# A change to a kernel

A Trainium2 kernel in raw Bass. Each change is traced through the code before it is run; then its result is given, and at the end why.

## The inputs

From the reference program:

~~~python
D_MODEL = 2048
BATCH = 1
SEQ = 256
DEPTH = 1
CHUNK = 64
PLE_DIM = 256
DN_HEADS = 16
DN_HEAD_DIM = 128
DN_WIDTH = DN_HEADS * DN_HEAD_DIM
SHORT_CONV = 4
CONV_CH = D_MODEL
CONV_KERNEL = 31
N_BRANCHES = 2
EPS = 1e-6
IN_SIZES = (3 * DN_WIDTH,
            DN_WIDTH,
            DN_HEADS,
            DN_HEADS,
            2 * CONV_CH,
            CONV_CH,
            N_BRANCHES * D_MODEL)
IN_COLS = sum(IN_SIZES)
N_HEADS = 16
QK_NOPE_DIM = 128
ROPE_DIM = 64
V_HEAD_DIM = 128
Q_LORA_RANK = 512
KV_LORA_RANK = 512
MLA_WIDTH = N_HEADS * V_HEAD_DIM
CONV_WIDTH = D_MODEL
CONV_K = 3
ROPE_THETA = 10000.0
RMS_EPS = 1e-6
BLOCK_Q = 128
IN_SPLIT = [
    Q_LORA_RANK,
    KV_LORA_RANK,
    ROPE_DIM,
    MLA_WIDTH,
    CONV_WIDTH,
    CONV_WIDTH,
    CONV_WIDTH,
    CONV_WIDTH,
    D_MODEL,
    D_MODEL,
]
IN_TOTAL = sum(IN_SPLIT)
_drawn_inputs = setup_inputs
def setup_inputs(seed=0):
    out = dict(first_inputs(seed))
    for name, value in second_inputs(seed + 1).items():
        if name != "x":
            out[name + "_2"] = value
    return out
def setup_inputs(seed=0):
    import zlib
    import numpy as np
    out = dict(_drawn_inputs(seed))
    spreads = {}
    factors = {'b_gate': 8.0,
     'b_dw': 2.892,
     'ln_b': 6.536,
     'pre_norm_g_2': 2.822,
     'q_a_norm_g_2': 8.0,
     'kv_a_norm_g_2': 8.0,
     'post_norm_g_2': 5.432}
    for name, (base, spread) in spreads.items():
        noise = np.random.default_rng([zlib.crc32(name.encode()), seed]).standard_normal(out[name].shape)
        drawn = base * np.exp(spread * noise) if base else spread * noise
        out[name] = __import__('jax').numpy.asarray(drawn.astype(out[name].dtype))
    for name, factor in factors.items():
        out[name] = (out[name] * factor).astype(out[name].dtype)
    return out
~~~

## The kernel

This version passes the check below. Parts that the changes do not touch are left out, as marked.

~~~python
from contextlib import ExitStack
import concourse.bass as bass
from concourse import mybir
ALU = mybir.AluOpType
ACT = mybir.ActivationFunctionType
AX = mybir.AxisListType
F32 = mybir.dt.float32
F32R = mybir.dt.float32r
I32 = mybir.dt.int32
P = 128
TOK = 256
TT = TOK // P
D = 2048
KT = D // P
NB = 512
NJ = D // NB
# ... lines 17 to 27 left out
HEADS, DK = 16, 128
SEQ_CHUNK = 64
GH = 4
TURNS = [h for m in range(GH // 2) for h in (m, m + GH // 2)]
TAPS = 31
LEVELS = 5
NCH = TOK // SEQ_CHUNK
# ... lines 35 to 40 stand in the diff
TURNS_FC = TURNS_YA + NJ - 1
TURNS_YC = TURNS_FC + 2 * NJ
MTR_YA, MTR_ATTN, MTR_Y = 0, 1, 1 + NJ
# ... lines 44 to 137 left out
    for name, iters, chunks, blocks in order:
# ... lines 139 to 145 left out
def scan_rows(n):
    rows, other = CHUNK_ROWS[n % 2], CHUNK_ROWS[1 - n % 2]
    return rows, [rows if h < GH // 2 else other for h in range(GH)]
# ... lines 149 to 152 left out
class Chain:
    def __init__(self, eng, sem):
        self.eng, self.sem, self.n = eng, sem, 0
    def inc(self, ins):
        ins.then_inc(self.sem, 1)
        self.n += 1
    def wait(self, lag=0):
        if self.n > lag:
            self.eng.wait_ge(self.sem, self.n - lag)
    def link(self, ins):
        self.inc(ins)
        self.wait()
    def step(self):
        self.eng.sem_inc(self.sem, 1)
        self.n += 1
        self.wait()
# ... lines 169 to 173 left out
def build_layer(nc, t, out):
# ... lines 175 to 177 left out
    def sem(name):
        if name not in sems:
            sems[name] = ctx.enter_context(nc.semaphore(name))
        return sems[name]
    def sb(name, shape, dt=F32, stack=ctx):
        return stack.enter_context(nc.sbuf_tensor(name, shape, dt))
# ... lines 184 to 203 left out
    with ctx:
        ident = sb("ident", [P, P])
        tri_incl = sb("tri_incl", [P, P])
# ... lines 207 to 213 stand in the diff
        pc = sb("pc", [P, KT, N_ROWS])
        pc2 = sb("pc2", [P, N_ROWS2])
        lnh = sb("lnh", [P, KT, 2])
        neg_half = sb("neg_half", [P, 1])
        beta = sb("beta", [P, TT, HEADS])
        qbeta = sb("qbeta", [P, TT, HEADS])
        glog = sb("glog", [P, TT, HEADS])
        egc = sb("egc", [P, TT, HEADS])
        egcT = sb("egcT", [P, TT * HEADS])
        kend = sb("kend", [P, TT, HEADS])
        egl = sb("egl", [P, TT, 2, HEADS])
        cos_t, sin_t = sb("cos_t", [P, TT, ROPE // 2]), sb("sin_t", [P, TT, ROPE // 2])
        stat = sb("stat", [P, 64])
        def to_row(name):
            gap = -nc.sbuf_base % ROW_BYTES
            if gap:
                sb(name, [P, gap // 4])
        to_row("pad_small")
        raw = sb("raw", [P, RAW, CHUNK])
        w_hi = sb("w_hi", [P, HL, HALF], F32R)
        w_lo = sb("w_lo", [P, HL, HALF], F32R)
        r1h, r1l = sb("r1h", [P, KT, TOK], F32R), sb("r1l", [P, KT, TOK], F32R)
        arena_at = nc.sbuf_base
        assert arena_at % ROW_BYTES == 0 and OWN_BYTES % ROW_BYTES == 0
        with ExitStack() as st:
            s1 = lambda n, shape, dt=F32: sb(n, shape, dt, st)
# ... lines 240 to 242 left out
            u = s1("u", [P, TT, NB])
            gtA, gtB = s1("gtA", [P, TT, NB]), s1("gtB", [P, TT, NB])
            bgt = s1("bgt", [P, 2, NB])
# ... lines 246 to 253 stand in the diff
            ba_const = s1("ba_const", [P, 2, HEADS])
            rope_f = s1("rope_f", [P, 6, TT, ROPE // 2])
            pos_i = s1("pos_i", [P, TT], I32)
# ... lines 257 to 260 left out
            with ExitStack() as st2:
                xt = sb("xt", [P, TT, D], F32, st2)
                crow = sb("crow", [P, SLOTS, P], F32, st2)
# ... lines 264 to 269 left out
            rows = s1("rows", [P, TOK])
            rdiag = s1("rdiag", [P, TT, P])
        with ExitStack() as st:
            s1 = lambda n, shape, dt=F32: sb(n, shape, dt, st)
# ... lines 274 to 288 left out
            otok, qdT = s1("otok", [P, TT, GH, P]), s1("qdT", [P, GH, TOK])
            decT, xs, bf, uinv, tinv = [s1(n, [P, TT, GH, SEQ_CHUNK]) for n in ("decT", "xs", "bf", "uinv", "tinv")]
            qkT = s1("qkT", [P, TT, GH, SEQ_CHUNK])
# ... lines 292 to 297 stand in the diff
            assert nc.sbuf_base <= arena_at + 4 * 4 * 1024 + 64
        tail_at = delta_at + 2 * KT * TOK * 4
        with ExitStack() as st:
            s1 = lambda n, shape, dt=F32: sb(n, shape, dt, st)
# ... lines 302 to 310 left out
        with ExitStack() as st:
            s1 = lambda n, shape, dt=F32: sb(n, shape, dt, st)
# ... lines 313 to 336 left out
        with ExitStack() as st:
            s1 = lambda n, shape, dt=F32: sb(n, shape, dt, st)
# ... lines 339 to 349 left out
        X = ctx.enter_context(nc.psum_tensor("aux", [P, 4, NB], F32))
# ... lines 351 to 353 left out
        def used(ph, hl, i=0):
# ... lines 355 to 359 left out
        def _(sp):
            def load(ph, cl, src, i=0, shape=None):
# ... lines 362 to 369 left out
                sp.dma_start(dst, src).then_inc(landed[k % RAW], 16)
# ... lines 371 to 376 left out
            def rows(src):
                return src.rearrange("r (k c) -> (r k) c", c=P)
            def place(r, n):
                slot, at = divmod(r * KT, P)
                return crow[at:at + n * KT, slot]
            for r, name in ((R_GPRE, "g_pre"), (R_LNG, "ln_g"), (R_LNB, "ln_b")):
                sp.dma_start(place(r, 1), rows(t[name])).then_inc(sem("gains_rows_landed"), 16)
            sp.dma_start(place(R_GPRE2, 1), rows(t["pre_norm_g_2"].rearrange("(a n) -> a n", a=1))).then_inc(sem("gains_rows_landed"), 16)
            sp.dma_start(place(R_CW2, TAPS2), rows(t["conv_w_2"])).then_inc(sem("gains_rows_landed"), 16)
# ... lines 386 to 389 left out
            sp.dma_start(place(R_BDW, 1), rows(t["b_dw"])).then_inc(sem("rows_landed"), 16)
# ... lines 391 to 421 left out
            with sp.Fori(0, NJ) as i:
# ... lines 423 to 427 left out
                for n, col in enumerate((C2_CG, C2_CIN, C2_ZC, C2_BG)):
# ... lines 429 to 439 left out
            for x in range(TT):
                for j in range(NJ):
                    js = slice(j * NB, (j + 1) * NB)
# ... lines 443 to 446 left out
        def _(pool):
            c = Chain(pool, sem("pool_order"))
            g = nc.gpsimd
            c.link(g.memset(ident[:], 0.0))
            c.link(g.affine_select(out=ident[:], in_=ident[:], compare_op=ALU.not_equal, fill=1.0, base=0,
# ... lines 452 to 454 left out
            def rsqrt(dst, src, scale, ready, value, post=None, half=None, square=None):
                pool.wait_ge(ready, value)
                n = src.shape[-1]
                c.link(g.tensor_scalar(dst, src, scale, EPS, ALU.mult, ALU.add))
                c.link(g.tensor_tensor(dst, dst, neg_half[:, 0:1].to_broadcast([P, n]), ALU.pow))
                if post is not None:
                    c.link(g.tensor_scalar(dst, dst, post, None, ALU.mult))
                if half is not None:
# ... lines 463 to 471 left out
            for m in (same, tri_incl, strict_lo):
                c.link(g.memset(m[:], 1.0))
                v = m[:].rearrange("p (b s) -> p b s", s=SEQ_CHUNK)
                c.link(g.affine_select(out=v, in_=v, compare_op=ALU.is_ge, fill=0.0, base=0,
                                       pattern=[[-SEQ_CHUNK, P // SEQ_CHUNK], [0, SEQ_CHUNK]], channel_multiplier=1))
                c.link(g.affine_select(out=v, in_=v, compare_op=ALU.is_ge, fill=0.0, base=SEQ_CHUNK - 1,
                                       pattern=[[SEQ_CHUNK, P // SEQ_CHUNK], [0, SEQ_CHUNK]], channel_multiplier=-1))
# ... lines 479 to 483 left out
            for n in range(2):
                c.link(g.memset(half_ones[n * SEQ_CHUNK:(n + 1) * SEQ_CHUNK, n, :], 1.0))
            c.link(g.memset(ones_mean[:], 1.0 / D))
# ... lines 487 to 493 stand in the diff
                c.link(g.affine_select(out=v, in_=v, compare_op=ALU.is_ge, fill=0.0, base=-s // 2,
                                       pattern=[[-s, P // s], [0, s]], channel_multiplier=1))
                c.link(g.affine_select(out=v, in_=v, compare_op=ALU.is_ge, fill=0.0, base=s - 1,
                                       pattern=[[s, P // s], [0, s]], channel_multiplier=-1))
            v = m1u_wide.rearrange("p (b s) -> p b s", s=2)
# ... lines 499 to 508 stand in the diff
                for q in range(P // TURN):
                    pool.dma_start(land[q * TURN:(q + 1) * TURN].rearrange("p (m c) -> p m c", c=P),
                                   src[:, q * P:(q + 1) * P].rearrange("(m t) c -> t m c", t=TURN)).then_inc(landed, 16)
            def turn(src, land, n):
                pool.dma_start(tok(turn_dram), src).then_inc(sem("turn_out"), 16)
# ... lines 514 to 551 left out
            def ln_out(q):
                pool.wait_ge(sem("ln_lo"), q + 1)
                for n, tile in ((0, luh), (1, lul)):
                    pool.dma_start(uT_dram[n, q], tile[:].rearrange("p a b -> p (a b)")).then_inc(sem("uT_out"), 16)
            def inverse_norm(i, dst, src, n):
                pool.wait_ge(sem("qk_square"), i * 2 + (n + 1))
                c.step()
                c.link(g.tensor_scalar(dcol[:, src], dcol[:, src], 0.25, EPS, ALU.mult, ALU.add))
                c.link(g.tensor_tensor(dcol[:, dst], dcol[:, src], neg_half[:, 0:1].to_broadcast([P, TT, GH]), ALU.pow))
# ... lines 561 to 599 left out
            def reload(src, dst, ph, i, q):
                pool.wait_ge(w_used, used(ph, ph.hn - 7 + 2 * q, i))
                for n, r in enumerate(dst):
                    pool.dma_start(r[:, CT * q:CT * (q + 1), :].rearrange("p a b -> p (a b)"), src[n, q]).then_inc(sem(f"operand_landed{q}"), 16)
# ... lines 604 to 611 left out
            pool.wait_ge(sem("uT_out"), 32 * NJ)
# ... lines 613 to 634 left out
            pool.wait_ge(sem("uT_out"), 32 * NJ)
# ... lines 636 to 641 left out
            def load_gate(kind, j, n):
                src = gate_dram[kind, bass.ds(j, 1)].rearrange("a p n -> p (a n)")
                pool.dma_start(gth[n].rearrange("p t n -> p (t n)"), src).then_inc(sem(f"tile_landed{n}"), 16)
# ... lines 645 to 738 left out
        def _(act):
            c = Chain(act, sem("act_order"))
            A = nc.scalar.activation
            def split(h, i=0, hn=0, kn=0):
# ... lines 743 to 747 left out
                nc.scalar.copy(w_hi[:, h % HL, 0:n], raw[:, k % RAW, x * HALF:x * HALF + n]).then_inc(hi_ready, 1)
            def ahead(ph, hl, i=0):
                split(ph.h0 + hl + LEAD, i, ph.hn, ph.kn)
            def sig(ins, name, value):
                ins.then_inc(sem(name), 1)
                act.wait_ge(sem(name), value)
# ... lines 754 to 758 left out
            def stationary_hi(dst, kt, bank, scale_col, tr_sem, tr_value, hi_sem, hi_value):
                act.wait_ge(tr_sem, tr_value)
                c.inc(A(dst[:, kt], X[:, bank, 0:TOK], ACT.Copy, scale=scale_col[0]))
                sig(A(dst[:, kt + 1], X[:, bank, TOK:2 * TOK], ACT.Copy, scale=scale_col[1]), hi_sem, hi_value)
# ... lines 763 to 883 left out
            def own(ph, hl, i, first):
                for n, (evac, _, pad, (_, conv_end), silu, back) in enumerate(OWN_FIRST if first else OWN):
                    if hl == back + 1 and n < 2:
# ... lines 887 to 898 left out
                        c.wait()
                for n, (evac, _, pad, (_, conv_end), silu, back) in enumerate(OWN_FIRST if first else OWN):
                    if hl == evac:
# ... lines 902 to 906 left out
                        for x in range(TT):
                            nc.scalar.copy(praw[:, x], acc[:, n % 2, x]).then_inc(acc_free[n % 2], 1)
                    if hl == pad and first:
# ... lines 910 to 912 left out
                        c.inc(nc.scalar.copy(cpad[:, 0:2, SHORT - 1:], X[:, b].rearrange("p (a b) -> p a b", a=2)))
                        sig(nc.scalar.copy(cpad[:, 2:4, SHORT - 1:], X[:, b + 1].rearrange("p (a b) -> p a b", a=2)),
# ... lines 915 to 921 left out
            def first_taps(hl):
                for n, (_, _, _, (conv, _), _, _) in enumerate(OWN_FIRST):
# ... lines 924 to 936 left out
            def delta(hl, dv):
# ... lines 938 to 944 left out
                if hl in (12, 14):
# ... lines 946 to 949 left out
                        ins = A(vb[:, x, h], X[:, 1, h * DK:(h + 1) * DK], ACT.Copy, scale=dcol[:, 6, x, h:h + 1])
                        if h < GH - 1:
                            c.inc(ins)
# ... lines 953 to 959 stand in the diff
                        sig(nc.scalar.copy(us[:, x].rearrange("p h d -> p (h d)"), X[:, x]), "u_ready", dv(2, x + 1))
                    for n, r in enumerate(CHUNK_ROWS):
                        act.wait_ge(sem("uw_done"), dv(4, TT + n + 1))
                        sig(nc.scalar.copy(wT[:, :, :, r].rearrange("p t h i -> p (t h) i"), X[:, 2 + n].rearrange("p (m i) -> p m i", i=SEQ_CHUNK)),
                            "w_ready", dv(2, n + 1))
                if hl in (18, 20, 22, 24):
                    n = (hl - 18) // 2
                    x, (rows, out_rows) = n // 2, scan_rows(n)
                    act.wait_ge(sem("o_done"), dv(4, n + 1))
                    for h in (0, GH // 2):
                        ins = nc.scalar.copy(otok[rows, x, h:h + GH // 2].rearrange("p h d -> p (h d)"), X[out_rows[h], 1, h * DK:(h + GH // 2) * DK])
# ... lines 971 to 973 left out
                    c.wait()
# ... lines 975 to 1008 left out
            for hl in range(ph.hn):
# ... lines 1010 to 1023 left out
                if hl in LN_HI:
                    q = LN_HI.index(hl)
                    act.wait_ge(sem("ln_out"), q + 1)
                    if q:
                        act.wait_ge(sem("uT_out"), 32 * q)
# ... lines 1029 to 1033 left out
            act.wait_ge(sem("uT_out"), 32 * NJ)
# ... lines 1035 to 1096 left out
            def projected(n):
# ... lines 1098 to 1100 left out
                c.wait()
                for x in range(TT):
                    nc.scalar.copy(e[:, x, 2 * n * NB:(2 * n + 1) * NB], acc[:, n, x]).then_inc(acc_free[n], 1)
# ... lines 1104 to 1186 left out
            def heads_evac(dst, bl, i, n=NB):
                act.wait_ge(w_used, used(ph, 2 * bl + 1, i))
                for x in range(TT):
                    nc.scalar.copy(dst(x), acc[:, bl % 2, x, 0:n]).then_inc(acc_free[bl % 2], 1)
# ... lines 1191 to 1194 left out
            for i in range(ph.iters):
                for hl in range(ph.hn):
# ... lines 1197 to 1209 left out
                    if hl == 14:
                        act.wait_ge(sem("smax_ready"), i + 1)
                        for h in range(GH):
                            for x, at in ((0, slice(0, P)), (1, slice(P, SCORES))):
                                keys = sc[:, h, at].rearrange("p (n q i) -> p q n i", q=P // TURN, i=TURN)
                                blocks = slice(h * 3 + at.start // P, h * 3 + at.stop // P)
# ... lines 1216 to 1254 left out
            for hl in range(ph.hn):
                ahead(ph, hl)
                if at_block(hl, 7) is not None and hl < ph.hn - 1:
# ... lines 1258 to 1262 left out
            for hl in range(ph.hn):
# ... lines 1264 to 1267 left out
                if at_block(hl, 0) is not None:
                    out_block(at_block(hl, 0))
            for x in range(TT):
                js = slice((NJ - 1) * NB, NJ * NB)
# ... lines 1272 to 1275 left out
                c.link(nc.scalar.copy(outst[:, x, js], acc[:, 1, x]))
                A(thz[:, x], outst[:, x, js], ACT.Square, accum_out=stat[:, 51 + NJ * (x + 1):52 + NJ * (x + 1)]).then_inc(acc_free[1], 1)
        @block.vector
        def _(dve):
            c = Chain(dve, sem("dve_order"))
            V = nc.vector
            TC2 = TT * GH
            def sig(ins, name, value):
                ins.then_inc(sem(name), 1)
                dve.wait_ge(sem(name), value)
            def split(h, i=0, hn=0):
# ... lines 1287 to 1290 left out
                V.tensor_tensor(w_lo[:, h % HL, 0:n], raw[:, k % RAW, x * HALF:x * HALF + n],
                                w_hi[:, h % HL, 0:n].bitcast(F32), ALU.subtract).then_inc(lo_ready, 1)
# ... lines 1293 to 1296 left out
            def rep(ap, n):
                return ap.unsqueeze(1).to_broadcast([P, n, ap.shape[1]])
            th = lambda tile: tile[:].rearrange("p t h d -> p (t h) d")
# ... lines 1300 to 1302 left out
                dve.wait_ge(sem("turn_landed"), TURN_LANDED * n)
                return blocks_turned(dst, land)
            def blocks_turned(dst, land):
# ... lines 1306 to 1311 stand in the diff
                    V.scalar_tensor_tensor(dst(x), tanh(x), 1.0, acc[:, s, x], ALU.add, ALU.mult).then_inc(acc_free[s], 1)
                dve.wait_ge(acc_free[s], free)
            dve.sem_inc(lo_ready, LO_CREDIT)
            c.inc(V.memset(upad[:, :, 0:TAPS - 1], 0.0))
            c.wait()
# ... lines 1317 to 1357 left out
            def stationary_lo(hi, lo, kt, src, gain, ready, value):
                dve.wait_ge(sem(ready), value)
                for a in range(2):
                    ins = V.scalar_tensor_tensor(lo[:, kt + a], src[:, a * TOK:(a + 1) * TOK], gain(kt + a),
                                                 hi[:, kt + a].bitcast(F32), ALU.mult, ALU.subtract)
# ... lines 1363 to 1414 left out
            def tap(k, cur, src, w, out):
                c.wait(tap.apart - 1)
# ... lines 1417 to 1446 left out
            with dve.Fori(0, ph.iters) as i:
# ... lines 1448 to 1460 left out
                c.wait()
# ... lines 1462 to 1487 left out
            def ln_centered(q):
                dve.wait_ge(sem("rows_ready"), 2)
                V.tensor_tensor(q4(y, q), q4(y, q), row4, ALU.subtract).then_inc(sem("ln_centered"), 1)
# ... lines 1491 to 1496 left out
            for hl in range(ph.hn):
# ... lines 1498 to 1503 left out
                if 16 + hl == 44:
                    c.wait()
# ... lines 1506 to 1510 left out
            def short_conv(hl, n, conv, conv_end, value, tap0):
# ... lines 1512 to 1516 left out
                for k, h in steps[len(steps) * (hl - conv) // m:len(steps) * (hl - conv + 1) // m]:
                    c.wait(GH - 1)
# ... lines 1519 to 1523 left out
                if hl == conv_end:
                    c.wait()
                    dve.sem_inc(sem("conv4_done"), 1)
            def own(ph, hl, i, tap0=0):
# ... lines 1528 to 1534 left out
                for n, (_, _, pad, (conv, conv_end), silu, back) in enumerate(OWN_FIRST if tap0 else OWN):
# ... lines 1536 to 1547 left out
                if hl == 31:
                    dve.wait_ge(sem("decay_cols"), i + 1)
                    sig(V.tensor_tensor(th(gm), rep(tri_c[:], TC2), over(col(7), SEQ_CHUNK), ALU.mult), "gm_ready", i + 1)
# ... lines 1551 to 1553 left out
            def delta(hl, dv):
# ... lines 1555 to 1557 left out
                if hl == 2:
                    dve.wait_ge(sem("cols_ready"), dv(1, 1))
                    c.inc(V.tensor_tensor(th(kbe), th(ktok), over(col(4), DK), ALU.mult))
                if hl == 2:
                    sig(V.tensor_tensor(th(ke), th(ktok), over(col(5), DK), ALU.mult), "k_scaled", dv(1, 1))
                    c.wait()
                if hl == 3:
                    dve.wait_ge(sem("B_done"), dv(1, 1))
                    dve.wait_ge(sem("decT_ready"), dv(1, 1))
# ... lines 1567 to 1573 stand in the diff
                    sig(V.tensor_tensor(th(qkT), chunks(1), th(decT), ALU.mult), "qkT_ready", dv(1, 1))
                for l in range(LEVELS):
# ... lines 1576 to 1584 stand in the diff
                        s = 4 << l
# ... lines 1586 to 1600 stand in the diff
                    short_conv(hl, 2, *V_CONV, dv(3, 3), 0)
                def v_silu(x):
                    dve.wait_ge(sem("cth_ready"), dv(3, 3))
                    at = slice(x * P, (x + 1) * P)
                    v = flat(cth).rearrange("p (h n) -> p h n", h=GH)[:, :, at]
                    sig(V.scalar_tensor_tensor(v, v, 1.0, cy[:, :, at], ALU.add, ALU.mult), "v_ready", dv(2, x + 1))
                if hl in (10, 11):
                    v_silu(hl - 10)
                for n in range(NCH):
                    x, (rows, out_rows) = n // 2, scan_rows(n)
                    if hl == 17 + 2 * n and n:
                        dve.wait_ge(sem("scan_done"), dv(SCAN, 2 * n))
                        for h in (0, GH // 2):
                            v = us[rows, x, h:h + GH // 2].rearrange("p h d -> p (h d)")
                            ins = V.tensor_tensor(v, v, X[out_rows[h], 0, h * DK:(h + GH // 2) * DK], ALU.subtract)
# ... lines 1616 to 1618 left out
                        c.wait()
                    if hl == 18 + 2 * n and n < NCH - 1:
# ... lines 1621 to 1623 left out
                        else:
# ... lines 1625 to 1630 left out
                            c.wait()
                if hl == 25:
                    dve.wait_ge(sem("o_sq"), dv(2, 1))
                    sig(V.tensor_reduce(col(11), th(osq), AX.X, ALU.add), "o_square", dv(1, 1))
                if hl == 28:
                    dve.wait_ge(sem("o_sq"), dv(2, 2))
                    sig(V.tensor_tensor(th(otok), th(otok), th(sz), ALU.mult), "o_gated", dv(1, 1))
                if hl == 30:
                    for q in range(2):
                        dve.wait_ge(sem("oT_hi"), dv(2, q + 1))
                        sig(V.scalar_tensor_tensor(ol[:, 2 * q:2 * q + 2], X[:, q].rearrange("p (a b) -> p a b", a=2), pc2[:, R2_DN:R2_DN + 1],
                                                   oh[:, 2 * q:2 * q + 2].bitcast(F32), ALU.mult, ALU.subtract), "oT_lo", dv(2, q + 1))
# ... lines 1643 to 1646 left out
            for hl in range(ph.hn):
# ... lines 1648 to 1660 left out
                if hl == 4:
                    dve.wait_ge(sem("rstd_ready"), RSTD_LN)
                    for x in range(TT):
                        c.inc(V.tensor_scalar(rdiag[:, x], ident[:], var[:, x:x + 1], float(D), ALU.mult, ALU.mult))
                    c.wait()
# ... lines 1666 to 1674 left out
                    sig(V.scalar_tensor_tensor(q4(y, q), q4(szT, q), 0.25, q4(y, q), ALU.mult, ALU.mult), "ln_out", q + 1)
                if hl in LN_LO:
                    q = LN_LO.index(hl)
# ... lines 1678 to 1683 stand in the diff
                for hl in range(ph.hn):
                    ahead(ph, hl, i)
                    delta(hl, dv)
# ... lines 1687 to 1707 left out
            def merged_lo(hi, lo, j, base):
                for q in range(2):
                    dve.wait_ge(sem("m_hi"), 2 * (base + j) + q + 1)
                    kt = slice(CT * j + 2 * q, CT * j + 2 * q + 2)
                    sig(V.scalar_tensor_tensor(lo[:, kt], X[:, q].rearrange("p (a b) -> p a b", a=2), 0.5,
                                               hi[:, kt].bitcast(F32), ALU.mult, ALU.subtract), "m_lo", 2 * (base + j) + q + 1)
            def turned_lo(hi, lo, tile, j, base):
                for q in range(2):
                    dve.wait_ge(sem("m_hi"), 2 * (base + j) + q + 1)
                    kt = slice(CT * j + 2 * q, CT * j + 2 * q + 2)
                    sig(V.scalar_tensor_tensor(lo[:, kt], tile[:, 2 * q:2 * q + 2], 0.5,
                                               hi[:, kt].bitcast(F32), ALU.mult, ALU.subtract), "m_lo", 2 * (base + j) + q + 1)
# ... lines 1720 to 1722 left out
            for hl in range(ph.hn):
                ahead(ph, hl)
                if at_block(hl, 0) is not None:
                    merge(at_block(hl, 0))
                if at_block(hl, 7) is not None and hl < ph.hn - 1:
                    merged_turned(mtmpT, m_land, TURNS_YA, at_block(hl, 7), 0)
                if at_block(hl, 9) is not None:
# ... lines 1730 to 1732 left out
            sig(V.tensor_tensor(flat(pTl), X[:, 2], flat(pTh).bitcast(F32), ALU.subtract), "once_ready", ONCE_P_LO)
            ph = PH["MIX"]
            def mix_gain(j):
                js = slice(j * NB, (j + 1) * NB)
                dve.wait_ge(acc_free[j % 2], freed(PH["MIX"], j))
                c.link(V.tensor_tensor(mix[:, :, js], mix[:, :, js], rep(gpost[:, js], TT), ALU.mult))
# ... lines 1739 to 1910 left out
            for i in range(ph.iters):
                for hl in range(ph.hn):
# ... lines 1913 to 1956 left out
                    if hl in (30, 31):
                        steps = [(k, a) for k in range(TAPS2) for a in range(CT)]
                        for k, a in steps[6 * (hl - 30):6 * (hl - 29)]:
                            c.wait(CT - 1)
# ... lines 1961 to 2056 left out
        def _(pe):
            T = nc.tensor
            r1, r2 = (r1h, r1l), (r2h, r2l)
            def gemm(ph, hl, i, ops, kt0, bl, start, stop, n=NB, off=0, kts=2):
# ... lines 2061 to 2065 left out
                for k in range(kts):
                    at = slice(k * NB + off, k * NB + off + n)
# ... lines 2068 to 2076 left out
            def gemm_channels(ph, hl, i, ops, kt0, bl, start, stop):
# ... lines 2078 to 2082 left out
                for k in range(2):
                    for a in range(CT):
                        at = slice(k * NB + a * P, k * NB + (a + 1) * P)
# ... lines 2086 to 2089 left out
            def half_tile(ph, hl, x, ops):
# ... lines 2091 to 2096 left out
                for k in range(2):
                    at = slice(k * NB, (k + 1) * NB)
# ... lines 2099 to 2128 left out
            T.transpose(X[:, 3, 0:n], crow[0:n, SLOT_GAINS], ident[0:n, 0:n]).then_inc(sem("rows_tr"), 1)
# ... lines 2130 to 2140 left out
            def rows_transposed():
# ... lines 2142 to 2146 left out
                T.transpose(X[:, 1, P:P + n], crow[0:n, SLOT_SC + 1], ident[0:n, 0:n]).then_inc(sem("rows_tr"), 1)
            def log_decays():
                pe.wait_ge(sem("mask_ready"), MASK_TRI)
                pe.wait_ge(sem("prep_ready"), PREP_GLOG)
                for x in range(TT):
                    T.matmul(X[:, 3, 64 + x * HEADS:64 + (x + 1) * HEADS], tri_incl[:], glog[:, x], start=True, stop=True)
                    T.matmul(X[:, 3, 96 + x * HEADS:96 + (x + 1) * HEADS], same[:], glog[:, x], start=True, stop=True)
                    for n in range(2):
                        at = 128 + (2 * x + n) * HEADS
# ... lines 2156 to 2191 left out
            def part_sums(tile, kt):
                r = CHUNK_ROWS[kt % 2]
                return T.matmul(X[r, 0, 0:TOK], ones_mean[:, 0:SEQ_CHUNK], tile, start=kt < 2, stop=kt >= KT - 2)
            for hl in range(ph.hn):
# ... lines 2196 to 2201 left out
                if hl == LN_MEAN + 1:
                    pe.wait_ge(sem("rows_ready"), 1)
                    T.matmul(X[:, 1, 0:TOK], ones_mean[:], rows[:], start=True, stop=True).then_inc(sem("small_done"), 1)
            ph = PH["QKVZ"]
            def own(ph, hl, i):
                for n, (_, to_channels, _, _, _, back) in enumerate(OWN if i else OWN_FIRST):
# ... lines 2208 to 2210 left out
                    if hl == back and n < 2:
                        pe.wait_ge(sem("s_ready"), i * 2 + (n + 1))
                        for x in range(TT):
                            for h in range(GH):
                                ins = T.transpose(X[:, 2 + x, h * DK:(h + 1) * DK], (qT, kT)[n][:, h, x * P:(x + 1) * P], ident[:])
                        ins.then_inc(sem("tok_tr"), 1)
            PAIRS = [(x, h) for x in range(TT) for h in range(GH)]
            def per_chunk(bank, lhsT, rhs):
                for m, (x, h) in enumerate(PAIRS):
# ... lines 2220 to 2231 stand in the diff
                return lambda x, h, r: tile[:, h, x * P + r.start:x * P + r.stop]
            def delta(hl, dv, i=None):
                if hl == 0:
                    pe.wait_ge(sem("tok_ready"), dv(2, 2))
                    per_chunk(2, columns_of(kT), columns_of(kT)).then_inc(sem("B_done"), 1)
                if hl == 1:
                    if dv(2, 0):
                        pe.wait_ge(sem("oT_hi"), dv(2, 0))
                        pe.wait_ge(sem("oT_lo"), dv(2, 0))
                    pe.wait_ge(sem("gm_ready"), dv(1, 1))
                    T.matmul(X[:, 0], strict_lo[:], gm[:].rearrange("p t h i -> p (t h i)"), start=True, stop=True).then_inc(sem("decay_done"), 1)
# ... lines 2243 to 2249 stand in the diff
                            pe.wait_ge(sem("qkT_ready"), dv(1, 1))
                            pe.wait_ge(sem("tinv_ready"), dv(1, 1))
# ... lines 2252 to 2268 stand in the diff
                    pe.wait_ge(sem("v_ready"), dv(2, x + 1))
                    if x:
                        pe.wait_ge(sem("vb_ready"), dv(2, x))
                    for h in range(GH):
                        at = h * TOK + x * P
                        ins = T.transpose(X[:, 1, h * DK:(h + 1) * DK], cth[:].rearrange("p a b -> p (a b)")[:, at:at + P], ident[:])
                    ins.then_inc(sem("v_tr"), 1)
# ... lines 2276 to 2281 stand in the diff
                            ins = T.matmul(X[r, x, h * P:(h + 1) * P], uinv[r, x, h], vb[r, x, h], start=True, stop=True)
                        if h == GH - 1:
                            ins.then_inc(sem("uw_done"), 1)
                    for m, (x, h) in enumerate(PAIRS):
                        for n, r in enumerate(CHUNK_ROWS):
                            ins = T.matmul(X[:, 2 + n, m * SEQ_CHUNK:(m + 1) * SEQ_CHUNK], kbe[r, x, h], uinv[r, x, h], start=True, stop=True)
                            if (x, h) == PAIRS[-1]:
                                ins.then_inc(sem("uw_done"), 1)
                for n in range(NCH):
                    x, (rows, out_rows) = n // 2, scan_rows(n)
                    hs = [slice(h * DK, (h + 1) * DK) for h in range(GH)]
                    if hl == 16 + 2 * n and n:
                        pe.wait_ge(sem("scan_ready"), dv(SCAN, 2 * n - 1))
                        for h in TURNS:
                            ins = T.matmul(X[out_rows[h], 0, hs[h]], wT[:, x, h, rows], state[:, h], start=True, stop=True)
                        ins.then_inc(sem("scan_done"), 1)
                    if hl == 17 + 2 * n:
# ... lines 2299 to 2302 left out
                        else:
                            pe.wait_ge(sem("scan_ready"), dv(SCAN, 2 * n))
                            pe.wait_ge(sem("o_ready"), dv(NCH, n))
                            for h in TURNS:
                                T.matmul(X[out_rows[h], 1, hs[h]], qdT[:, h, x * P + rows.start:x * P + rows.stop], state[:, h], start=h % (GH // 2) == 0, stop=False)
                        for h in TURNS:
                            ins = T.matmul(X[out_rows[h], 1, hs[h]], qkT[rows, x, h], us[rows, x, h],
                                           start=n == 0 and h % (GH // 2) == 0, stop=(h + 1) % (GH // 2) == 0)
                        ins.then_inc(sem("o_done"), 1)
                        if n < NCH - 1:
                            for h in range(GH):
                                ins = T.matmul(X[:, 0, hs[h]], ke[rows, x, h], us[rows, x, h], start=True, stop=True)
# ... lines 2315 to 2318 left out
            for hl in range(ph.hn):
# ... lines 2320 to 2326 left out
                if hl == 2:
                    pe.wait_ge(sem("ln_sq"), NJ + 1)
                    for x in range(TT):
                        ins = T.matmul(X[:, x, TOK:TOK + 1], lnt[:, 0, x * P:(x + 1) * P], ones_mean[:, 0:1], start=True, stop=True)
                    ins.then_inc(sem("ln_sq_used"), 1)
                if hl == 4:
                    pe.wait_ge(sem("once_ready"), ONCE_RDIAG)
                    for x in range(TT):
                        ins = T.matmul(X[:, 1, x * P:(x + 1) * P], ones_mean[:], rdiag[:, x], start=True, stop=True)
                    ins.then_inc(sem("small_done"), 1)
                own(ph, hl, 0)
            for i in range(1, NJ):
                dv = lambda per, n: (i - 1) * per + n
                for hl in range(ph.hn):
                    model_half(ph, hl, i, r1)
                    if hl == 9:
                        pe.wait_ge(sem("inv_ready"), dv(LEVELS, 2))
# ... lines 2344 to 2546 left out
    for name, first, blocks in PERMUTED:
        w = arrays[name].copy()
        for at in range(first, first + blocks * NB, NB):
# ... lines 2550 to 2563 left out
~~~

## The check

Each version is built for the chip and then run in the instruction-level simulator with its race detector on. The run must end, and the outputs must be finite and agree with the reference within bounds. A version can fail by a data race, a semaphore race, a deadlock, NaN or inf, wrong values, a read of memory that it has not written, or a refusal by the build. The simulator fills memory that was never written with NaN and refuses most reads of bytes that still belong to an earlier tile.

## Change 1, to the kernel above

~~~diff
--- before.py
+++ after.py
@@ -35,6 +35,9 @@
 SCAN = 2 * (NCH - 1)
 CHUNK_ROWS = [slice(c * SEQ_CHUNK, (c + 1) * SEQ_CHUNK) for c in range(TOK // 2 // SEQ_CHUNK)]
 EARLY, LATE = slice(0, SEQ_CHUNK // 2), slice(SEQ_CHUNK // 2, SEQ_CHUNK)
+BLK = SEQ_CHUNK // 2
+BLOCKS = [slice(b * BLK, (b + 1) * BLK) for b in range(P // BLK)]
+IN_CHUNK = [(EARLY, LATE)[b % 2] for b in range(P // BLK)]
 TURN = 32
 TURN_LANDED = 16 * (P // TURN)
 TURNS_YA = NJ
@@ -207,7 +210,8 @@
         strict_lo = sb("strict_lo", [P, P])
         same = sb("same", [P, P])
         half_ones = sb("half_ones", [P, 2, P])
-        lvl = sb("lvl", [P, LEVELS, SEQ_CHUNK])
+        lvl = sb("lvl", [P, LEVELS - 1, BLK])
+        ident_b = sb("ident_b", [P, BLK])
         m1u = sb("m1u", [P, SEQ_CHUNK])
         tri_c, ident_c = sb("tri_c", [P, SEQ_CHUNK]), sb("ident_c", [P, SEQ_CHUNK])
         ones_mean = sb("ones_mean", [P, P])
@@ -246,8 +250,8 @@
             th0 = s1("th0", [P, TT, NB])
             sz0 = s1("sz0", [P, TT, NB])
             narrow_t = sz0[:, 0, 0:TOK]
-            lvl_wide = th0[:].rearrange("p t n -> p (t n)")[:, 0:LEVELS * P].rearrange("p (l n) -> p l n", l=LEVELS)
-            m1u_wide = th0[:].rearrange("p t n -> p (t n)")[:, LEVELS * P:(LEVELS + 1) * P]
+            lvl_wide = th0[:].rearrange("p t n -> p (t n)")[:, 0:(LEVELS - 1) * P].rearrange("p (l n) -> p l n", l=LEVELS - 1)
+            m1u_wide = th0[:].rearrange("p t n -> p (t n)")[:, (LEVELS - 1) * P:LEVELS * P]
             pcw = s1("pcw", [P, CT, TAPS + 1])
             bat = s1("bat", [P, TT, 2 * HEADS])
             ba_tmp = s1("ba_tmp", [P, 6, TT, HEADS])
@@ -292,6 +296,9 @@
             state = s1("state", [P, GH, DK])
             oh, ol = s1("oh", [P, GH, TOK], F32R), s1("ol", [P, GH, TOK], F32R)
             gm = xs
+            halves_of = lambda tile: [tile[:].rearrange("p t h i -> p (t h i)")[:, n * TT * GH * BLK:(n + 1) * TT * GH * BLK]
+                                      .rearrange("p (m i) -> p m i", i=BLK) for n in range(2)]
+            (tinv_b, uinv_b), xs_b = halves_of(tinv), halves_of(xs)[0]
             egc_rep = osq[:].rearrange("p t h d -> p (t h d)").rearrange("p (h n) -> p h n", h=GH)
         with ExitStack() as st:
             gy = sb("gy", [P, TT, D], F32, st)
@@ -487,7 +494,7 @@
             pool.sem_inc(sem("mask_ready"), 1)
             c.link(g.memset(lvl_wide, 0.0))
             c.link(g.memset(m1u_wide, 0.0))
-            for l in range(LEVELS):
+            for l in range(LEVELS - 1):
                 s = 4 << l
                 v = lvl_wide[:, l, :].rearrange("p (b s) -> p b s", s=s)
                 c.link(g.memset(v[:, :, 0:s // 2], 1.0))
@@ -499,10 +506,13 @@
             c.link(g.affine_select(out=v[:, :, 1], in_=v[:, :, 1], compare_op=ALU.not_equal, fill=1.0, base=0,
                                    pattern=[[-2, P // 2]], channel_multiplier=1))
             for rows_ in CHUNK_ROWS:
-                c.inc(g.tensor_copy(lvl[rows_], lvl_wide[rows_, :, rows_]))
                 c.inc(g.tensor_copy(m1u[rows_], m1u_wide[rows_, rows_]))
                 c.inc(g.tensor_copy(tri_c[rows_], tri_incl[rows_, rows_]))
                 c.inc(g.tensor_copy(ident_c[rows_], ident[rows_, rows_]))
+            c.wait()
+            for b in BLOCKS:
+                c.link(g.tensor_copy(lvl[b], lvl_wide[b, :, b]))
+                c.link(g.tensor_copy(ident_b[b], ident[b, b]))
             c.wait()
             pool.sem_inc(sem("mask_ready"), 1)
             def read_quarters(land, src, landed):
@@ -953,7 +963,14 @@
                     sig(ins, "vb_ready", dv(2, x + 1))
                 if hl == 5:
                     act.wait_ge(sem("tinv_tr"), dv(1, 1))
-                    sig(nc.scalar.copy(tinv[:].rearrange("p t h i -> p (t h i)"), X[:, 2]), "tinv_ready", dv(1, 1))
+                    sig(nc.scalar.copy(tinv_b.rearrange("p m i -> p (m i)"), X[:, 2, 0:TT * GH * BLK]), "tinv_ready", dv(1, 1))
+                if hl == 13:
+                    act.wait_ge(sem("inv_ready"), dv(LEVELS, LEVELS - 1))
+                    for b, at in zip(BLOCKS, IN_CHUNK):
+                        ins = nc.scalar.copy(uinv[b].rearrange("p t h i -> p (t h) i")[:, :, at], uinv_b[b])
+                        if b is not BLOCKS[-1]:
+                            c.inc(ins)
+                    sig(ins, "u_diag", dv(1, 1))
                 if hl == 16:
                     for x in range(TT):
                         act.wait_ge(sem("uw_done"), dv(4, x + 1))
@@ -1306,6 +1323,7 @@
                 return V.transpose(dst.rearrange("p a (m t) -> p m a t", t=TURN), land.rearrange("p (m a t) -> p m a t", a=CT, t=TURN))
             banks = lambda b: X[:, b:b + 2].rearrange("p b (h d) -> p (b h) d", h=GH)
             chunks = lambda b: X[:, b].rearrange("p (m d) -> p m d", d=SEQ_CHUNK)
+            blocks = lambda b: X[:, b, 0:TC2 * BLK].rearrange("p (m d) -> p m d", d=BLK)
             def gated(dst, tanh, s, done, free):
                 dve.wait_ge(w_used, done)
                 for x in range(TT):
@@ -1567,7 +1585,8 @@
                     c.link(V.tensor_tensor(th(decT), th(decT), over(col(1), SEQ_CHUNK), ALU.mult))
                     sig(V.tensor_tensor(th(bf), chunks(2), th(decT), ALU.mult), "bf_ready", dv(1, 1))
                     c.link(V.tensor_tensor(th(xs), th(bf), rep(m1u[:], TC2), ALU.mult))
-                    sig(V.tensor_tensor(th(uinv), rep(ident_c[:], TC2), th(xs), ALU.subtract), "uinv_ready", dv(1, 1))
+                    c.link(V.tensor_tensor(uinv_b, rep(ident_b[:], TC2), th(xs)[:, :, EARLY], ALU.subtract))
+                    sig(V.tensor_tensor(uinv_b, uinv_b, th(xs)[:, :, LATE], ALU.subtract), "uinv_ready", dv(1, 1))
                 if hl == 4:
                     dve.wait_ge(sem("qk_done"), dv(1, 1))
                     c.link(V.tensor_tensor(th(decT), th(decT), rep(tri_c[:], TC2), ALU.mult))
@@ -1576,9 +1595,9 @@
                     if hl == 6 + 2 * l:
                         dve.wait_ge(sem("lx_done"), dv(LEVELS, l + 1))
                         if l < LEVELS - 1:
-                            ins = V.tensor_tensor(th(xs), chunks(0), rep(lvl[:, l, :], TC2), ALU.mult)
+                            ins = V.tensor_tensor(xs_b, blocks(0), rep(lvl[:, l], TC2), ALU.mult)
                         else:
-                            ins = V.tensor_tensor(th(xs)[:, :, EARLY], chunks(0)[:, :, EARLY], rep(lvl[:, l, EARLY], TC2), ALU.mult)
+                            ins = V.tensor_copy(xs_b, blocks(0))
                         sig(ins, "xs_ready", dv(LEVELS, l + 1))
                     if hl == 7 + 2 * l:
                         dve.wait_ge(sem("ly_done"), dv(LEVELS, l + 1))
@@ -1586,15 +1605,13 @@
                         late = lambda ap: ap.rearrange("p m (b s) -> p (m b) s", s=s)[:, :, s // 2:]
                         early = lambda ap: ap.rearrange("p m (b s) -> p (m b) s", s=s)[:, :, 0:s // 2]
                         if l == LEVELS - 1:
-                            for r in CHUNK_ROWS:
-                                rows = slice(r.start + EARLY.start, r.start + EARLY.stop)
-                                u_late = th(uinv)[rows, :, LATE]
-                                ins = V.tensor_tensor(u_late, u_late, chunks(0)[rows, :, LATE], ALU.subtract)
-                                if r is CHUNK_ROWS[0]:
+                            for b in BLOCKS[::2]:
+                                ins = V.tensor_scalar(th(uinv)[b, :, LATE], blocks(0)[b], -1.0, None, ALU.mult)
+                                if b is BLOCKS[0]:
                                     c.inc(ins)
                         else:
-                            c.inc(V.tensor_tensor(late(th(uinv)), late(th(uinv)), late(chunks(0)), ALU.subtract))
-                            ins = V.tensor_tensor(early(th(tinv)), early(th(tinv)), early(chunks(2)), ALU.subtract)
+                            c.inc(V.tensor_tensor(late(uinv_b), late(uinv_b), late(blocks(0)), ALU.subtract))
+                            ins = V.tensor_tensor(early(tinv_b), early(tinv_b), early(blocks(2)), ALU.subtract)
                         sig(ins, "inv_ready", dv(LEVELS, l + 1))
                         c.wait()
                 if V_CONV[0] <= hl <= V_CONV[1]:
@@ -1678,6 +1695,8 @@
                     dve.wait_ge(sem("ln_hi"), q + 1)
                     sig(V.tensor_tensor(lul[:], q4(y, q), luh[:].bitcast(F32), ALU.subtract), "ln_lo", q + 1)
             z_silu(ph, 0)
+            dve.wait_ge(sem("uT_out"), 32 * NJ)
+            c.link(V.memset(uinv[:], 0.0))
             c.restart()
             with dve.Fori(1, NJ) as i:
                 dv = lambda per, n: i * per + (n - per)
@@ -2220,12 +2239,24 @@
                     for r in CHUNK_ROWS:
                         ins = T.matmul(X[r, bank, m * SEQ_CHUNK:(m + 1) * SEQ_CHUNK], lhsT(x, h, r), rhs(x, h, r), start=True, stop=True)
                 return ins
-            def per_corner(out, lhsT, lhs, rhsT, rhs):
-                for m, (x, h) in enumerate(PAIRS):
-                    for r in CHUNK_ROWS:
-                        ins = T.matmul(X[r.start + out.start:r.start + out.stop, 0, m * SEQ_CHUNK + rhs.start:m * SEQ_CHUNK + rhs.stop],
-                                       lhsT[r, x, h, lhs], rhsT[r, x, h, rhs], start=True, stop=True)
+            def per_block(bank, lhsT, rhs):
+                for m in range(len(PAIRS)):
+                    for b in range(len(BLOCKS)):
+                        ins = T.matmul(X[BLOCKS[b], bank, m * BLK:(m + 1) * BLK], lhsT(m, b), rhs(m, b), start=True, stop=True)
                 return ins
+            def across(lhsT, rhs, src, dst):
+                for m in range(len(PAIRS)):
+                    for b in range(0, len(BLOCKS), 2):
+                        ins = T.matmul(X[BLOCKS[b + dst], 0, m * BLK:(m + 1) * BLK], lhsT(m, b + src), rhs(m, b + src), start=True, stop=True)
+                return ins
+            def block_of(tile):
+                return lambda m, b: tile[BLOCKS[b], m]
+            def within(m, b):
+                x, h = PAIRS[m]
+                return bf[BLOCKS[b], x, h, IN_CHUNK[b]]
+            def above(m, b):
+                x, h = PAIRS[m]
+                return bf[BLOCKS[b], x, h, LATE]
             def rows_of(tile):
                 return lambda x, h, r: tile[r, x, h]
             def columns_of(tile):
@@ -2243,7 +2274,7 @@
                     per_chunk(1, columns_of(kT), columns_of(qT)).then_inc(sem("qk_done"), 1)
                 if hl == 4:
                     pe.wait_ge(sem("uinv_ready"), dv(1, 1))
-                    per_chunk(2, rows_of(uinv), lambda x, h, r: ident[r, r]).then_inc(sem("tinv_tr"), 1)
+                    per_block(2, block_of(uinv_b), lambda m, b: ident[BLOCKS[b], BLOCKS[b]]).then_inc(sem("tinv_tr"), 1)
                 for l in range(LEVELS):
                     if hl == 5 + 2 * l:
                         if l == 0:
@@ -2252,17 +2283,17 @@
                         else:
                             pe.wait_ge(sem("inv_ready"), dv(LEVELS, l))
                         if l < LEVELS - 1:
-                            ins = per_chunk(0, rows_of(bf), rows_of(tinv))
+                            ins = per_block(0, within, block_of(tinv_b))
                         else:
-                            ins = per_corner(LATE, bf, LATE, tinv, EARLY)
+                            ins = across(above, block_of(tinv_b), 0, 1)
                         ins.then_inc(sem("lx_done"), 1)
                     if hl == 6 + 2 * l:
                         pe.wait_ge(sem("xs_ready"), dv(LEVELS, l + 1))
                         if l == LEVELS - 1:
-                            ins = per_corner(EARLY, xs, EARLY, uinv, LATE)
+                            ins = across(block_of(xs_b), block_of(uinv_b), 1, 0)
                         else:
-                            per_chunk(0, rows_of(xs), rows_of(uinv))
-                            ins = per_chunk(2, rows_of(uinv), rows_of(xs))
+                            per_block(0, block_of(xs_b), block_of(uinv_b))
+                            ins = per_block(2, block_of(uinv_b), block_of(xs_b))
                         ins.then_inc(sem("ly_done"), 1)
                 if hl in (11, 13):
                     x = (hl - 11) // 2
@@ -2276,6 +2307,7 @@
                 if hl == 15:
                     pe.wait_ge(sem("vb_ready"), dv(2, 2))
                     pe.wait_ge(sem("inv_ready"), dv(LEVELS, LEVELS))
+                    pe.wait_ge(sem("u_diag"), dv(1, 1))
                     pe.wait_ge(sem("k_scaled"), dv(1, 1))
                     for x, h in PAIRS:
                         for r in CHUNK_ROWS:
~~~

### Trace

1. Hunks in order.
- Constants: `BLK` = 32; `BLOCKS` = partitions 0:32, 32:64, 64:96, 96:128; `IN_CHUNK` = EARLY, LATE, EARLY, LATE.
- `lvl` becomes [128, 4, 32]; new `ident_b` [128, 32].
- `lvl_wide` covers 4 levels; `m1u_wide` moves to `th0` columns 512:640.
- Views [128, 8, 32]: `tinv_b` = `tinv` columns 0:256, `uinv_b` = `tinv` columns 256:512, `xs_b` = `xs` columns 0:256.
- GpSimd: 4 mask levels; `lvl` and `ident_b` copied per block.
- ScalarE: hl 5 copies `X[:, 2, 0:256]` to `tinv_b`; hl 13 copies `uinv_b` into `uinv`, new semaphore `u_diag`.
- VectorE: `blocks(b)` view; `uinv_b` set up; levels on block views; last level writes the corner of `uinv`; one `memset(uinv)` behind `uT_out`.
- TensorE: `per_block` on banks 0 and 2, `across` on bank 0; hl 15 waits `u_diag`.

2. Space. `lvl` drops from 1280 to 512 bytes a partition and `ident_b` adds 128. The three views allocate nothing. SBUF use shrinks.

3. GpSimd masks. Do the new copies read finished data? `c.wait()` precedes the loop and every copy is `c.link`ed, so the ordering between Q7 cores rests on semaphores. The largest level is `s = 4 << 3` = 32, which tiles a 32-block. `mask_ready` is still incremented once, after the last `c.wait()`.

4. Initial inverse. `m1u` is 1 at (row 2j, column 2j+1) of a chunk. For rows 0:32 the ones lie in EARLY columns and LATE is zero; for rows 32:64 the reverse. So `ident_b - xs[EARLY] - xs[LATE]` is the diagonal block on every partition. `bf` carries a `decT` factor whose exp is in left-out lines; the old `xs` read the same values. Does the write to `uinv_b` overtake the previous trip's readers, TensorE at hl 14 and ScalarE at hl 13? VectorE waited `ly_done` for level 4 in that trip. It also waits `B_done`, which TensorE increments after its earlier `pe.wait_ge(sem("u_diag"))`. Both readers are complete.

5. Arithmetic of the last level, chunk 0. `across(above, tinv_b, 0, 1)` gives B12ᵀ·T11 on partitions 32:64, with T11 = U11ᵀ, that is (U11·B12)ᵀ. `tensor_copy(xs_b, blocks(0))` takes all 128 partitions; partitions 0:32 hold level 3's output in columns 0:256, so they are written bytes. `across(xs_b, uinv_b, 1, 0)` gives U11·B12·U22 on partitions 0:32, and the factor −1.0 makes the corner of the inverse. The old code subtracted from a zero corner, which is the same value. The lower-left corner of `uinv` comes from the memset and is never rewritten.

6. `u_diag`. With `LEVELS` = 5, ScalarE waits `inv_ready` ≥ 4, 9, 14, 19 over four trips, the level 3 increment from VectorE's hl 13. TensorE waits `u_diag` ≥ 1, 2, 3, 4. Could a later increment meet ScalarE's wait? Both increments come from VectorE and each `sig` waits on its own, so the count is unambiguous. Level 4 leaves `uinv_b` unwritten, so ScalarE and TensorE only read it together. VectorE's corner write (partitions 0:32, 64:96, LATE) is disjoint from ScalarE's (0:32 EARLY, 32:64 LATE, 64:96 EARLY, 96:128 LATE). The previous trip's hl 15 matmuls on `uinv` finished before `uw_done`, which ScalarE waited at hl 16. Three of the four copies increment `act_order` and only the last increments `u_diag`; the Trainium skill, "PSUM — Partial Sum Buffer", calls the ScalarE queue strict FIFO, and the `vb_ready` group has the same shape. A deadlock needs VectorE's hl 13 to depend on ScalarE beyond hl 13; its printed waits include `ly_done` and, earlier, `cth_ready`, whose increment is in left-out lines.

7. The memset. `uinv` is allocated in a later `ExitStack` over the arena, so its bytes alias earlier tiles. The memset waits `uT_out` ≥ 128, the last DMA out of `luh`/`lul`. Which tiles share these bytes is in left-out lines. The wait itself can be met: `ln_out(q)` needs `ln_lo`, which VectorE has signalled for all q by then.

8. Operand placement in `per_block`. Each matmul has K = 32, M = 32, N = 32. For b = 0..3, `lhsT`, `rhs` and the output all start at partition 0, 32, 64, 96. The Trainium skill, "TensorE: Matmul & The Clock Gate", allows tile positions at 0/32/64/96 matching the operand starts, so these are legal. In `across` the row position is 0 or 64 with the column position 32 or 96, then rows 32 or 96 with columns 0 or 64; legal as well.

9. Are concurrent row tiles writing one bank a collision? In `per_block`, trip m issues four matmuls: row tile b writes quadrant b of the bank, columns 32m:32m+32. Different row tiles always hit different quadrants, and one quadrant is always written by one row tile. The PSUM page measured the collision for different row tiles on one bank × quadrant; its vendor quotation is stricter and names the bank. `per_chunk` already has this diagonal form with two row tiles on disjoint quadrant pairs. Inside one `across` call, row tile 0 writes quadrant 1 and row tile 2 writes quadrant 3, disjoint again.

10. Row tile changes on one quadrant of bank 0, between groups.
- hl 12: `per_block(0, ...)` then `per_block(2, ...)`, with `ly_done` on the last.
- hl 13: `pe.wait_ge(sem("inv_ready"), dv(5, 4))`, which follows `ly_done`; row tile 0 then writes quadrant 1, last written by row tile 1. Ordered.
- hl 14: `xs_ready` follows `lx_done`; row tile 1 writes quadrant 0. Ordered, and VectorE's copy of bank 0 is complete.
- hl 15: waits `inv_ready` 5, which follows `ly_done` and VectorE's reads of `blocks(0)`.
- hl 4, bank 2: `uinv_ready` follows VectorE's read of `chunks(2)`, which followed `B_done`.
- hl 5, bank 0: `qkT_ready` and `tinv_ready` waits are unchanged.
- hl 6, bank 2: `xs_ready` follows `lx_done`, which follows `tinv_ready`, so ScalarE's read is over.
Every matmul has `start=True`, so no accumulation bits matter.

11. Engine operands. VectorE ops take at most one PSUM input, and two SBUF inputs always start at partition 0. The `tensor_scalar` starts at partition 0 or 64 on both sides. ScalarE copies start on quadrant boundaries, [32, 8, 32] on both sides. `late`/`early` on [128, 8, 32] with s = 4..32 merge m and b contiguously: at s = 32 the view is [128, 8, 16]. At l = 4 the lambdas with s = 64 are not called. `xs_b` overwrites `gm` bytes only after `decay_done`-dependent steps, as `th(xs)` at hl 3 does.

12. Weighing. No fault follows from the printed lines. The arithmetic matches the old recursion, counts on `inv_ready` and `u_diag` agree, and every quadrant handover has a wait. The riskiest new access is `V.memset(uinv[:], 0.0)` on aliased arena bytes, guarded by `dve.wait_ge(sem("uT_out"), 32 * NJ)`; next is the four-row-tile use of one bank, closed by the quadrant-disjoint outputs `X[BLOCKS[b], bank, ...]`. A race report on either is possible, as is a refusal at partition 96, but neither is shown. The forecast is a pass.

Verdict before the run: it passes the check (chance of passing: 62 in 100).

### Result

The version passed the check. It also gave the right result on a Trainium2 chip.

## Why change 1 passed

A near version failed with a data race:

~~~text
RaceCondition: Serialization hazard (Pool instruction with Q7 core 2 reading SBUF partitions 32-47 then Pool instruction with Q7 core 0 reading SBUF partitions 32-47): the earlier instruction is Pool instruction #47 and engine Pool is only synchronized with Pool instructions through #44 when the current instruction issues; two Q7 cores both reading, or both writing, the same 16 SBUF partitions at the same time can corrupt data and hang the Pool engine (seen on trn2 hardware). Make the Pool engine wait for the earlier instruction's completion before it issues the current one.
Earlier instruction:
[cut]
~~~

From that version to this one:

~~~diff
--- before.py
+++ after.py
@@ -510,7 +510,8 @@
                 c.inc(g.tensor_copy(tri_c[rows_], tri_incl[rows_, rows_]))
                 c.inc(g.tensor_copy(ident_c[rows_], ident[rows_, rows_]))
+            c.wait()
             for b in BLOCKS:
-                c.inc(g.tensor_copy(lvl[b], lvl_wide[b, :, b]))
-                c.inc(g.tensor_copy(ident_b[b], ident[b, b]))
+                c.link(g.tensor_copy(lvl[b], lvl_wide[b, :, b]))
+                c.link(g.tensor_copy(ident_b[b], ident[b, b]))
             c.wait()
             pool.sem_inc(sem("mask_ready"), 1)
@@ -964,5 +965,5 @@
                     act.wait_ge(sem("tinv_tr"), dv(1, 1))
                     sig(nc.scalar.copy(tinv_b.rearrange("p m i -> p (m i)"), X[:, 2, 0:TT * GH * BLK]), "tinv_ready", dv(1, 1))
-                if hl == 14:
+                if hl == 13:
                     act.wait_ge(sem("inv_ready"), dv(LEVELS, LEVELS - 1))
                     for b, at in zip(BLOCKS, IN_CHUNK):
~~~

The most fragile place was the GpSimd mask setup. The message reports two Pool instructions in which different Q7 cores, core 2 and then core 0, read SBUF partitions 32-47 with no wait between them. The rule comes from the message: two cores both reading, or both writing, the same 16 partitions at once can corrupt data and hang Pool.

The earlier instruction is cut. The likely pair is a chunk copy over partitions 0:64, such as `tensor_copy(ident_c[rows_], ident[rows_, rows_])`, then a block copy starting at partition 32, `lvl[b]` or `ident_b[b]`. In the near version all of these were only `c.inc`ed. The passing version puts `c.wait()` after the chunk loop and `c.link`s each block copy, so every block copy is issued after the instructions before it have completed.

The message has core 0 on partitions 32-47 and forbids read against read. The unlinked chunk copies also stand in the passing kernel. They start at partition 0 or 64, so copies with one start likely use the same cores, and copies with different starts touch disjoint partitions. The near version on a chip: not run.

The trace in hindsight. Step 3 decided it by naming `c.wait()` and the `c.link`ed copies, but it asked about reading finished data; the hazard shown is two cores reading the same partitions. Step 12 ranked the memset and the row tiles as riskiest and left these copies out.

Steps 4, 6 and 7 rested on left-out lines: the `decT` exp, the `cth_ready` increment, and the tiles aliasing `uinv`. The pass settles those for the checker, along with the partition-96 operands and the four row tiles in one bank; the chip run also gave the right result.

To carry over. When a change adds GpSimd instructions whose partition range starts elsewhere than that of neighbouring GpSimd instructions over the same partitions, check that a completion wait separates them, even where both only read.
